# A change to a kernel

A Trainium2 kernel in raw Bass. Each change is traced through the code before it is run; then its result is given, and at the end why.

## The inputs

From the reference program:

~~~python
D_MODEL = 2048
BATCH = 1
SEQ = 256
DEPTH = 1
PLE_DIM = 256
MIX_WIDTH = D_MODEL // 2
CHUNK = 64
EPS = 1e-6
GLA_HEADS = 4
GLA_DK = MIX_WIDTH // 8
GLA_DV = MIX_WIDTH // GLA_HEADS
GLA_LORA = 16
GLA_GATE_NORMALIZER = 16.0
RWKV_HEAD = 64
RWKV_HEADS = MIX_WIDTH // RWKV_HEAD
RWKV_W_LORA = 64
RWKV_A_LORA = 64
RWKV_V_LORA = 32
RWKV_G_LORA = 160
RWKV_GN_EPS = 64e-5
RET_HEADS = 4
RET_DK = MIX_WIDTH // 8
RET_DV = MIX_WIDTH // RET_HEADS
ROPE_BASE = 10000.0
D_FF = 5504
CONV_W = 3
GLA_QK = GLA_HEADS * GLA_DK
GLA_SPLITS = (GLA_QK, 2 * GLA_QK, 2 * GLA_QK + MIX_WIDTH, 2 * GLA_QK + 2 * MIX_WIDTH)
GLA_COLS = 2 * GLA_QK + 2 * MIX_WIDTH + GLA_LORA
RWKV_SPLITS = (MIX_WIDTH, 2 * MIX_WIDTH, 3 * MIX_WIDTH, 3 * MIX_WIDTH + RWKV_W_LORA,
               3 * MIX_WIDTH + RWKV_W_LORA + RWKV_A_LORA)
RWKV_COLS = 3 * MIX_WIDTH + RWKV_W_LORA + RWKV_A_LORA + RWKV_G_LORA
RET_QK = RET_HEADS * RET_DK
RET_SPLITS = (RET_QK, 2 * RET_QK, 2 * RET_QK + MIX_WIDTH)
~~~

The reference program's inputs, by name, type and shape:

~~~text
x: float32 [1, 256, 2048]
p: float32 [1, 1, 256, 256]
positions: int32 [1, 256]
mix_norm: float32 [1, 2048]
w_in: float32 [1, 2048, 15664]
gla_w_decay: float32 [1, 16, 512]
gla_b_decay: float32 [1, 512]
gla_norm: float32 [1, 256]
rwkv_mu: float32 [1, 3360]
rwkv_w0: float32 [1, 1024]
rwkv_w2: float32 [1, 64, 1024]
rwkv_a0: float32 [1, 1024]
rwkv_a2: float32 [1, 64, 1024]
rwkv_g2: float32 [1, 160, 1024]
rwkv_k_k: float32 [1, 1024]
rwkv_k_a: float32 [1, 1024]
rwkv_r_k: float32 [1, 16, 64]
rwkv_ln_w: float32 [1, 1024]
rwkv_ln_b: float32 [1, 1024]
rwkv_v0: float32 [0, 1024]
rwkv_v1: float32 [0, 1024, 32]
rwkv_v2: float32 [0, 32, 1024]
w_br_gla: float32 [1, 1024, 2048]
w_br_rwkv: float32 [1, 1024, 2048]
w_br_ret: float32 [1, 1024, 2048]
w_o: float32 [1, 2048, 2048]
ffn_norm: float32 [1, 2048]
w_up: float32 [1, 2048, 11008]
conv_w: float32 [1, 3, 5504]
conv_b: float32 [1, 5504]
w_down: float32 [1, 5504, 2048]
ple_norm: float32 [1, 2048]
w_ple_gate: float32 [1, 2048, 2048]
w_ple_proj: float32 [1, 256, 2048]
final_norm: float32 [2048]
~~~

## The kernel

This version passes the check below. Parts that the changes do not touch are left out, as marked.

~~~python
import math
from contextlib import ExitStack
import numpy as np
import concourse.bass as bass
from concourse import mybir
F32 = mybir.dt.float32
F32R = mybir.dt.float32r
I32 = mybir.dt.int32
U8 = mybir.dt.uint8
ALU = mybir.AluOpType
ACT = mybir.ActivationFunctionType
P = 128
T = 256
D = 2048
MW = 1024
DFF = 5504
PLE = 256
DT, MT, FT = D // P, MW // P, DFF // P
HEADS = 4
DK = 128
DV = 256
GLA_LORA = 16
RCOLS = 3 * MW + 64 + 64 + 160
GLA0, RWKV0 = 0, 2 * 512 + 2 * MW + GLA_LORA
RET0 = RWKV0 + RCOLS
GATE0 = RET0 + 2 * 512 + 2 * MW
EPS = 1e-6
GN_EPS = 64e-5
C_DECAY = math.exp(-0.5)
CL = 128
NC = T // CL
CH = 1024
RING = 4
_COLS = [("mix", 16), ("ffn", 16), ("ple", 16), ("fin", 16), ("mu", 27), ("w0", 8), ("a0", 8), ("k_k", 8),
         ("k_a", 8), ("r_k", 8), ("ln_w", 8), ("ln_b", 8), ("bdec", 4), ("gnorm", 2), ("cw0", FT), ("cw1", FT),
         ("cw2", FT), ("cb", FT), ("invf", 1), ("pad", 1)]
COL = {}
for _n, _k in _COLS:
    COL[_n] = sum(COL[m][1] for m in COL), _k
NPRM = sum(k for _, k in _COLS)
S_MISC = 0
S_KR = S_MISC + 8
S_QKVG = S_KR + 32
S_V = S_QKVG + 96
S_GB = S_V + 16
S_RW = S_GB + 96
S_O = S_RW + 48
S_UP = S_O + 32
S_DOWN = S_UP + 172
# ... lines 50 to 55 stand in the diff
    KB = 1024
    ctx = ExitStack()
    with ctx:
        def at(name, shape, off, dt=F32):
            return nc.alloc_sbuf_tensor_at(name, shape, dt, offset=off)
        def sem(name):
            return ctx.enter_context(nc.semaphore(name))
        o = FIX
        RAW = at("raw", [P, RING, CH], o); o += 16 * KB
        WH = at("w_hi", [P, RING, CH], o, F32R); o += 16 * KB
        WL = at("w_lo", [P, RING, CH], o, F32R); o += 16 * KB
        HH = at("h_hi", [P, DT, T], o, F32R); o += 16 * KB
        HL = at("h_lo", [P, DT, T], o, F32R); o += 16 * KB
# ... lines 69 to 75 stand in the diff
        U = o
        assert U + 119 * KB <= 229344, U
        def un(name, shape, kb, dt=F32):
            return at(name, shape, U + int(kb * KB), dt)
        EPSC, GNEPSC, RKC = ES[:, MT:MT + 1], ES[:, MT + 1:MT + 2], ES[:, MT + 2:MT + 3]
        IDENT, BLK, ONES, PERM = CST[:, 0, :], CST[:, 1, :], CST[:, 2, :], CST[:, 3, :]
        def prmc(name, k):
            return PRM[:, COL[name][0] + k:COL[name][0] + k + 1]
# ... lines 84 to 90 stand in the diff
        UBUF = un("shift_u", [P, 4, T + 1], 112)
        DBUF = un("shift_d", [P, 4, T], 107)
        LORA = un("lora", [P, 4, MW], 64)
        LG = un("log_a", [P, HEADS, T], 88)
        LT1 = un("log_t1", [P, HEADS, T], 80)
        LT2 = un("log_t2", [P, HEADS, T], 84)
        BR = un("branch", [P, 2, 24, T], 40)
        MD = un("mid_diff", [P, 4], 117)
        T1 = un("t1", [P, 4, T], 96)
        T2 = un("t2", [P, 4, T], 100)
        T3 = un("t3", [P, 4, T], 104)
        T4 = un("t4", [P, 4, T], 108)
        SG = un("sig", [P, 4, T], 112)
        ROW1 = un("one_row", [P, T], 118)
        COS = un("cos", [P, T], 92)
        SIN = un("sin", [P, T], 93)
        RT = un("rope_t", [P, 2, T], 94)
        PI32 = un("pos", [P, T], 104, I32)
        RA = un("angle", [P, T], 105)
        RB = un("angle_b", [P, T], 106)
        RC = un("angle_c", [P, T], 107)
        DM = un("dmask", [P, HEADS, 384], 96)
        SR = un("scores", [P, 2, 384], 102)
        RS4 = un("att_rs", [P, HEADS, T], 92)
        GI = un("gla_inc", [P, HEADS, T], 92)
        GD = un("gla_dec", [P, HEADS, T], 96)
        GSC = un("gla_sc", [P, 2, NC, CL], 100)
        GKT = un("gla_kt", [P, 2, CL], 102)
        GS = un("gla_s", [P, 2, DV], 103)
        GES = un("gla_es", [P, HEADS], 105)
        GMD = un("gla_md", [P, HEADS], 106)
        OP = [un(f"o_parts{b}", [P, 2, MT, T], 48 + 24 * b, F32R) for b in range(2)]
        AR = un("st_ar", [P, NC, 2, CL], 40)
        BP = un("st_b", [P, 2, T], 42)
        KP = un("st_k", [P, 2, T], 44)
        BS = un("st_b_all", [P, T], 46)
        KS = MISC[:, 0, :]
        VS = un("st_v", [P, T], 47)
# ... lines 129 to 132 left out
        TM = un("t_inv", [P, 4, CL], 88)
        ZM = un("t_inv_t", [P, 4, CL], 90)
# ... lines 135 to 162 left out
        PXH = at("p_hi", [P, 2, T], MSK_AT, F32R)
        PXL = at("p_lo", [P, 2, T], MSK_AT + 2 * KB, F32R)
        GP = un("ple_gate", [P, 4, T], 38)
        DP = [ctx.enter_context(nc.psum_tensor(f"dense{s}", [P, 4, T], F32)) for s in range(2)]
        BK = [ctx.enter_context(nc.psum_tensor(f"side{s}", [P, 512], F32)) for s in range(4)]
# ... lines 168 to 187 left out
        lora_mm = sem("lora_mm")
        lora_read = sem("lora_read")
        log_sp = sem("log_sp")
        g_sig = sem("g_sig")
        kk_sq = sem("kk_sq")
        kk_ssq = sem("kk_ssq")
        kk_root = sem("kk_root")
        dec_in = sem("dec_in")
        dec_exp = sem("dec_exp")
        rw_prep = sem("rw_prep")
        pos_loaded = sem("pos_loaded")
        dm_loaded = sem("dm_loaded")
        trig_in = sem("trig_in")
        trig_out = sem("trig_out")
        rope_mm = sem("rope_mm")
        rope_read = sem("rope_read")
        rope_done = sem("rope_done")
        sc_mm = sem("sc_mm")
        sc_read = sem("sc_read")
        ov_mm = sem("ov_mm")
        ov_read = sem("ov_read")
        on_sq = sem("on_sq")
        on_ssq = sem("on_ssq")
        on_root = sem("on_root")
        o_final = sem("o_final")
        op_hi = sem("op_hi")
        op_lo = sem("op_lo")
        gdec_in = sem("gdec_in")
        gdec_exp = sem("gdec_exp")
        gqk = sem("gqk")
        gkt_mm = sem("gkt_mm")
        gkt_read = sem("gkt_read")
        gs_mm = sem("gs_mm")
        gs_read = sem("gs_read")
        zeroed = sem("zeroed")
        staged = sem("staged")
        rk_staged = sem("rk_staged")
        bgram = sem("bgram")
# ... lines 226 to 233 stand in the diff
        p1_read = sem("p1_read")
        delta_mm = sem("delta_mm")
        t_grown = sem("t_grown")
        rhs_mm = sem("rhs_mm")
        rhs_read = sem("rhs_read")
        u_mm = sem("u_mm")
        u_read = sem("u_read")
        s_mm = sem("s_mm")
        s_read = sem("s_read")
        y_mm = sem("y_mm")
        y_read = sem("y_read")
        mean_mm = sem("mean_mm")
        centred = sem("centred")
        var_sq = sem("var_sq")
        var_mm = sem("var_mm")
        var_read = sem("var_read")
        bonus_done = sem("bonus_done")
        merged = sem("merged")
        g2_loaded = sem("g2_loaded")
        g_mm = sem("g_mm")
        g_read = sem("g_read")
        gn_root = sem("gn_root")
        orw = sem("orw")
        orw_lo = sem("orw_lo")
        mg_hi = sem("mg_hi")
        mg_lo = sem("mg_lo")
        x_again = sem("x_again")
        conv_done = sem("conv_done")
        gelu_done = sem("gelu_done")
        act_f = sem("act_f")
        act_hi = sem("act_hi")
        act_lo = sem("act_lo")
        p_loaded = sem("p_loaded")
        p_hi = sem("p_hi")
        p_lo = sem("p_lo")
        p_proj = sem("p_proj")
        ple_sig = sem("ple_sig")
        ple_used = sem("ple_used")
# ... lines 272 to 278 left out
        def mask(k, n):
            return MSK[:, k, :].unsqueeze(1).to_broadcast([P, n, P])
        def half(x, lv, h):
            names = "u " if len(x.shape) == 3 else ""
            v = x.rearrange(f"p {names}(g h m) -> p {names}g h m", h=2, m=2 ** lv)
            return v[:, :, :, h, :] if names else v[:, :, h, :]
        def packed(bank, lv, u=None):
            if u is None:
                return bank[:, 0:2 * P].rearrange("p (u g m) -> p u g m", u=4, m=2 ** lv)
            return bank[:, u * 64:(u + 1) * 64].rearrange("p (g m) -> p g m", m=2 ** lv)
        def half_mask(k, lv, h):
            x = half(MSK[:, k, :], lv, h)
            return x.unsqueeze(1).to_broadcast([P, 4, x.shape[1], x.shape[2]])
        def panel_read(eng, p):
            eng.wait_ge(set_free[p % 2], p // 2 + 2)
        class Steps:
            def __init__(self, eng, s):
                self.eng, self.sem, self.n, self.i, self.per, self.at0 = eng, s, 0, None, 0, 0
            def link(self, ins):
                self.n += 1
                ins.then_inc(self.sem, 1)
                self.eng.wait_ge(self.sem, lin(self.n, self.per, self.i))
            def enter(self, i, per):
                self.i, self.per, self.at0 = i, per, self.n
# ... lines 303 to 322 left out
        def _(pe):
# ... lines 324 to 436 left out
            def gla_scores(hd):
# ... lines 438 to 445 left out
                nc.tensor.transpose(BK[1][:, 0:P], k[:, 0:P], IDENT).then_inc(gkt_mm, 1)
# ... lines 447 to 498 left out
                            panel_read(pe, p - 2)
                            panel_read(pe, p - 1)
                        else:
                            gla_out(c // 2 - 1)
                        gla_scores(c // 2)
                    elif q == 4:
                        gla_state(c // 2)
                    elif (q, c) == (5, 0):
                        gla_out(HEADS - 1)
                    elif (q, c) == (5, 3):
                        head_norm_sum(1)
            for b in range(2):
                for q in range(6 + 2 * b):
                    begin(p)
                    for c in range(8):
                        n = S_QKVG + 48 * b + 8 * q + c
                        if q in (2, 3):
                            chunk_v(n, 0, None, 2 * c, p % 2)
                        else:
                            chunk(n, 0, None, 2 * c, p % 2, h, DT - 1)
                        side(b, q, c)
                    p += 1
            for b in range(2):
                pe.wait_ge(op_lo, b + 1)
                if b == 0:
                    pe.wait_ge(op_lo, 2)
                    pe.wait_ge(zeroed, 8)
                base = S_GB + 48 * b
                with pe.Fori(0, 4) as i:
                    def rank(value, per=1):
                        return lin(per * 4 * b + value, per, i)
                    def grams(which):
                        x, done, banks = ((BP, bgram, (0, 1)), (KP, kgram, (2, 3)))[which]
                        pe.wait_ge(staged, rank(STAGED, STAGED))
                        pe.wait_ge((bonus_done, var_read)[which], rank(1))
                        for c in range(NC):
                            for e in range(2):
                                ins = mm(BK[banks[c]][:, e * 2 * CL:(e + 1) * 2 * CL],
# ... lines 537 to 547 stand in the diff
                            nc.tensor.transpose(BK[2][:, c * P:(c + 1) * P], VS[:, c * CL:(c + 1) * CL], IDENT)
# ... lines 549 to 555 stand in the diff
                            ins = mm(packed(BK[1], lv, u), XT[:, u, :], half(TM[:, u, :], lv, 0), start=(u == 0),
                                     stop=(u == 3), skip_group_check=True)
                        ins.then_inc(p1_mm, 1)
# ... lines 559 to 565 stand in the diff
                        for u in range(4):
                            ins = mm(packed(BK[3], lv, u), P1S[:, u, :], half(ZM[:, u, :], lv, 1), start=(u == 0),
                                     stop=(u == 3), skip_group_check=True)
                        ins.then_inc(delta_mm, 1)
                    def vh(c, e):
                        return VP[:, c, 3 * e, :]
                    def rhs(c):
                        if c == 0:
                            pe.wait_ge(vt_read, rank(1))
                            pe.wait_ge(kgram_read, rank(1))
                        else:
                            pe.wait_ge(s_read, rank(1))
                            mm(BK[0][:, 0:P], AR[:, 1, 0, :], SB[:, :], start=True, stop=False,
                               skip_group_check=True)
                        for e in range(2):
                            ins = mm(BK[0][:, e * 64:(e + 1) * 64], LAK[:, 2 * c + e, :], vh(c, e),
                                     start=(c == 0 and e == 0), stop=(e == 1), skip_group_check=True)
                        ins.then_inc(rhs_mm, 1)
                    def solve(c):
                        pe.wait_ge(rhs_read, rank(c + 1, 2))
                        pe.wait_ge(t_grown, rank(LEVELS - 1, LEVELS - 1))
                        for e in range(2):
                            ins = mm(BK[1][:, e * 64:(e + 1) * 64], ZM[:, 2 * c + e, :], RH[:, e * 64:(e + 1) * 64],
                                     start=(e == 0), stop=(e == 1), skip_group_check=True)
                        ins.then_inc(u_mm, 1)
                    def state():
                        pe.wait_ge(u_read, rank(1, 2))
                        mm(BK[2][:, 0:P], BKT[:, 0, :], UP[:, 0, 0:4:3, :], start=True, stop=False)
                        mm(BK[2][:, 0:P], BKT[:, 1, :], VP[:, 0, 0:4:3, :], start=False, stop=True).then_inc(s_mm, 1)
                    def outputs(c):
                        pe.wait_ge(u_read, rank(c + 1, 2))
                        t = slice(c * CL, (c + 1) * CL)
                        if c == 1:
                            mm(BK[3][:, t], SB[:, :], AR[:, 1, 1, :], start=False, stop=False,
                               skip_group_check=True)
                        for e in range(2):
                            mm(BK[3][:, t], UP[:, c, 2 * e:2 * e + 2, :], GRB[:, 2 * c + e, :], start=(c == 0 and e == 0),
                               stop=False, skip_group_check=True)
                            ins = mm(BK[3][:, t], VP[:, c, 2 * e:2 * e + 2, :], GRK[:, 2 * c + e, :], start=False,
                                     stop=(e == 1), skip_group_check=True)
                        if c == 1:
                            ins.then_inc(y_mm, 1)
                    def means():
                        pe.wait_ge(y_read, rank(1))
                        pe.wait_ge(rk_staged, rank(3, 3))
                        mm(BK[0][:, 0:T], BLK, YS[:, :], start=True, stop=True)
                        mm(BK[1][:, 0:T], BLK, PR[:, :], start=True, stop=True).then_inc(mean_mm, 1)
                    def variances():
                        pe.wait_ge(var_sq, rank(1))
                        mm(BK[2][:, 0:T], BLK, SQS[:, :], start=True, stop=True).then_inc(var_mm, 1)
                    def hop(s):
                        if s == 0:
# ... lines 618 to 628 stand in the diff
                        elif s == 17:
                            solve(0)
                        elif s == 18:
                            state()
                            outputs(0)
                        elif s == 19:
                            rhs(1)
                        elif s == 20:
                            solve(1)
                        elif s == 21:
                            outputs(1)
                        elif s == 22:
                            means()
                        else:
                            variances()
                    begin(p, 2, i)
                    for c in range(8):
                        chunk(base + c, 12, i, 2 * c, p % 2, h, DT - 1, hop=lambda r: hop(2 * c + r))
                    begin(p + 1, 2, i)
                    for c in range(4):
                        chunk(base + 8 + c, 12, i, 2 * c, (p + 1) % 2,
                              lambda k: (OP[b][:, 0, k // 2 + 4 * (k % 2), :], OP[b][:, 1, k // 2 + 4 * (k % 2), :]), MT - 1,
                              hop=lambda r: hop(16 + 2 * c + r))
                p += 8
            pe.wait_ge(g2_loaded, 16)
            pe.wait_ge(var_read, 9)
            pe.wait_ge(bonus_done, 9)
            for q in range(4):
                begin(p)
                for c in range(8):
                    chunk(S_RW + 8 * q + c, 0, None, 2 * c, p % 2, h, DT - 1)
                    if q == 0:
                        if c >= 4:
                            pe.wait_ge(g_read, c - 3)
                        w = slice(c * P, (c + 1) * P)
                        mm(BK[c % 4][:, 0:T], G2[:, 0, w], MISC[:, 1, :], start=True, stop=False)
                        mm(BK[c % 4][:, 0:T], G2[:, 1, w], MISC[:, 2, :], start=False, stop=True).then_inc(g_mm, 1)
                p += 1
            pe.wait_ge(orw_lo, 1)
            with pe.Fori(0, 2) as i:
                for q in range(2):
                    begin(p + q, 2, i)
                    for c in range(4):
                        chunk(S_RW + 32 + 4 * q + c, 8, i, 2 * c, (p + q) % 2,
                              lambda k: (OPR[0][:, k, :], OPR[1][:, k, :]), MT - 1)
            p += 4
            with pe.Fori(0, 2) as i:
                for q in range(2):
                    begin(p + q, 2, i)
                    for c in range(8):
                        group(mg_lo, 0, c)
                        chunk(S_O + 8 * q + c, 16, i, 2 * c, (p + q) % 2, h, DT - 1)
            p += 4
            begin(p)
            for c in range(8):
# ... lines 684 to 727 left out
        def _(act):
            a = nc.scalar.activation
            steps = Steps(act, act_step)
            def hi(n, step=0, i=None):
# ... lines 732 to 735 left out
                a(WH[:, slot, :], RAW[:, slot, :], ACT.Copy).then_inc(hi_ready, 1)
# ... lines 737 to 744 left out
            def h_hi(k, g, sq):
                act.wait_ge(h_ready, 4 * k + g + 1)
                a(HH[:, 4 * g:4 * g + 4, :], sq[:, 4 * g:4 * g + 4, :], ACT.Copy).then_inc(hh_ready, 1)
# ... lines 748 to 763 left out
            a(UBUF[:, 0:3, 1:T + 1], DP[0][:, 0:3, :], ACT.Copy).then_inc(set_free[0], 1)
# ... lines 765 to 772 left out
            with act.Fori(0, 2) as i:
                for q in range(2):
# ... lines 775 to 779 left out
                    a(UBUF[:, :, 1:T + 1], DP[s][:, :, :], ACT.Copy).then_inc(set_free[s], 1)
# ... lines 781 to 793 left out
            def log_sigmoid():
                act.wait_ge(lora_read, 20)
                steps.link(a(LT1[:, :, :], LG[:, :, :], ACT.Abs))
                steps.link(a(LT1[:, :, :], LT1[:, :, :], ACT.Exp, scale=-1.0))
# ... lines 798 to 810 left out
            def o_read(b, hd):
                act.wait_ge(ov_mm, 4 * b + hd + 1)
                bank = BK[3] if b else BK[2 + hd % 2]
                a(BR[:, b, hd:8:4, :], bank[:, :].rearrange("p (e t) -> p e t", e=2), ACT.Copy).then_inc(ov_read, 1)
# ... lines 815 to 822 left out
            def output_hi(b):
                act.wait_ge(o_final, b + 1)
                a(OP[b][:, 0, :, :], BR[:, b, 0:8, :], ACT.Copy).then_inc(op_hi, 1)
            def side(b, q, c):
# ... lines 827 to 843 left out
                else:
# ... lines 845 to 855 left out
                    elif q == 4 and c % 2 == 0:
                        hd = c // 2
                        act.wait_ge(gkt_mm, hd + 1)
                        a(GKT[:, hd % 2, :], BK[1][:, 0:P], ACT.Copy).then_inc(gkt_read, 1)
                        if hd:
                            o_read(1, hd - 1)
                    elif q == 4:
# ... lines 863 to 865 left out
                        a(GS[:, hd % 2, :], BK[2][:, 0:DV], ACT.Copy, scale=GES[:, hd:hd + 1]).then_inc(gs_read, 1)
                    elif (q, c) == (5, 0):
                        o_read(1, 3)
                        head_squares(1)
                    elif (q, c) == (5, 3):
                        head_roots(1)
                    elif (q, c) == (6, 3):
                        output_hi(1)
            for b in range(2):
                for q in range(6 + 2 * b):
                    s = p % 2
                    for c in range(8):
                        tick(S_QKVG + 48 * b + 8 * q + c)
                        side(b, q, c)
                    panel_end(S_QKVG + 48 * b + 8 * q + 7)
                    if q < 2:
                        a(BR[:, b, 4 * q:4 * q + 4, :], DP[s][:, :, :], ACT.Copy).then_inc(set_free[s], 1)
                    elif q < 4:
                        for t in range(2):
                            lo_t = 8 + 4 * t + 2 * (q - 2)
                            ins = a(BR[:, b, lo_t:lo_t + 2, :], DP[s][:, 2 * t:2 * t + 2, :], ACT.Copy)
                        ins.then_inc(set_free[s], 1)
                    elif q < 6:
                        if q == 4:
                            act.wait_ge(shift_out, 5)
                        else:
                            panel_read(act, p - 1)
                        a(SG[:, :, :], DP[s][:, :, :], ACT.Sigmoid).then_inc(g_sig, 1)
                    else:
                        act.wait_ge(shift_out, q)
                        a(UBUF[:, :, 1:T + 1], DP[s][:, :, :], ACT.Copy).then_inc(set_free[s], 1)
                    p += 1
            act.wait_ge(shift_out, 8)
            for b in range(2):
                base = S_GB + 48 * b
                with act.Fori(0, 4) as i:
                    def rank(value, per=1):
                        return lin(per * 4 * b + value, per, i)
# ... lines 904 to 911 stand in the diff
                            a(BKT[:, :, :].rearrange("p a b -> p (a b)"), BK[2][:, 2 * P:], ACT.Copy)\
                                .then_inc(vt_read, 1)
                        elif 2 <= k < 8:
                            act.wait_ge(p1_mm, rank(k - 1, LEVELS - 1))
                            a(half(P1S[:, :, :], k - 1, 0), packed(BK[1], k - 1), ACT.Copy).then_inc(p1_read, 1)
                        elif k in (8, 9):
                            act.wait_ge(rhs_mm, rank(k - 7, 2))
                            a(RH[:, :], BK[0][:, 0:P], ACT.Copy).then_inc(rhs_read, 1)
                        if k in (8, 10):
                            c = (k - 8) // 2
                            act.wait_ge(u_mm, rank(c + 1, 2))
                            a(UP[:, c, 0:4:3, :], BK[1][:, 0:P].rearrange("p (e q) -> p e q", e=2), ACT.Copy)\
                                .then_inc(u_read, 1)
                        if k == 10:
                            act.wait_ge(y_mm, rank(2))
                            a(YS[:, :], BK[3][:, 0:T], ACT.Copy).then_inc(y_read, 1)
                        if k == 11:
                            act.wait_ge(centred, rank(1))
                            a(SQS[:, :], KRV[:, bass.ds(MT + 4 * b + i, 1), :].rearrange("p a b -> p (a b)"),
                              ACT.Square).then_inc(var_sq, 1)
                            act.wait_ge(var_mm, rank(1))
                            a(RWA[:, bass.ds(4 * b + i, 1), :].rearrange("p a b -> p (a b)"), BK[2][:, 0:T],
                              ACT.Copy).then_inc(var_read, 1)
                        if k == 7:
                            panel_end(base + 7, 12, i)
                            if b == 0:
                                a(MG[:, bass.ds(4 * i, 4), :], DP[p % 2][:, :, :], ACT.Sigmoid)\
                                    .then_inc(set_free[p % 2], 1)
                            else:
                                act.wait_ge(merged, lin(1, 1, i))
                                a(GT1[:, :, :], DP[p % 2][:, :, :], ACT.Sigmoid).then_inc(set_free[p % 2], 1)
                p += 8
            act.wait_ge(var_read, 9)
            a(RT8[:, :, :], RWA[:, :, :], ACT.Sqrt, scale=1.0 / 64, bias=GNEPSC).then_inc(gn_root, 1)
            act.wait_ge(merged, 5)
            for q in range(4):
                for c in range(8):
                    tick(S_RW + 8 * q + c)
                    if q == 0:
                        act.wait_ge(g_mm, c + 1)
                        a(GG[:, c, :], BK[c % 4][:, 0:T], ACT.Copy).then_inc(g_read, 1)
                    elif (q, c) == (1, 2):
                        act.wait_ge(orw, 1)
                        a(OPR[0][:, :, :], KRV[:, MT:2 * MT, :], ACT.Copy).then_inc(orw, 1)
# ... lines 956 to 958 left out
            for q in range(4):
# ... lines 960 to 962 left out
                a(HH[:, 4 * q:4 * q + 4, :], MG[:, 4 * q:4 * q + 4, :], ACT.Copy).then_inc(mg_hi, 1)
# ... lines 964 to 978 left out
            def act_high(w, i, pc):
# ... lines 980 to 982 left out
                a(AH[:, bass.ds(tile, tiles), :], AV[:, 0:tiles, :], ACT.Copy).then_inc(act_hi, 1)
# ... lines 984 to 1007 left out
            for q in range(4):
                for c in range(22):
# ... lines 1010 to 1014 left out
                    elif (q, c) == (0, 14):
                        act.wait_ge(p_loaded, 16)
                        a(PXH[:, :, :], PX[:, :, :], ACT.Copy).then_inc(p_hi, 1)
# ... lines 1018 to 1023 left out
            for q in range(4):
# ... lines 1025 to 1031 left out
                a(PG[:, 4 * q:4 * q + 4, :], DP[p % 2][:, :, :], ACT.Copy).then_inc(set_free[p % 2], 1)
# ... lines 1033 to 1052 left out
        def _(dve):
            v = nc.vector
            steps = Steps(dve, dve_step)
            link = steps.link
# ... lines 1057 to 1083 left out
            def residual(p, q, gain):
# ... lines 1085 to 1087 left out
                at = COL[gain][0] + 4 * q
                v.tensor_tensor(SQ[:, t, :], XR[:, t, :], bcast(PRM[:, at:at + 4], T), ALU.mult).then_inc(h_ready, 1)
# ... lines 1090 to 1113 left out
            c2 = float(np.float32(two_pi - c1) - np.float32(two_pi - c1) % np.float32(2.0 ** -19))
# ... lines 1115 to 1131 left out
            with dve.Fori(0, 2) as i:
                steps.enter(i, 2)
# ... lines 1134 to 1139 left out
            steps.leave(2)
            p += 4
            def prepare(b, step):
                t = slice(4 * b, 4 * b + 4)
                kx, rx, ax, bx = KRV[:, t, :], KRV[:, MT + 4 * b:MT + 4 * b + 4, :], RWA[:, t, :], RWB[:, t, :]
                def chan(name):
                    at = COL[name][0] + 4 * b
                    return bcast(PRM[:, at:at + 4], T)
# ... lines 1148 to 1201 left out
            def gla_mask(hd):
# ... lines 1203 to 1206 left out
                v.copy_predicated(GSC[:, hd % 2, :, :], mask(1, 2), BK[0][:, 0:T].rearrange("p (c t) -> p c t", c=2))\
# ... lines 1208 to 1255 left out
                        gi = GI[:, :, :].rearrange("p m (c t) -> p (m c) t", c=NC)
                        v.tensor_tensor(GD[:, :, :].rearrange("p m (c t) -> p (m c) t", c=NC), gi,
                                        gi[:, :, 63:64].to_broadcast([P, HEADS * NC, CL]), ALU.subtract)
                        v.tensor_tensor(GMD[:, :], GI[:, :, 191:192].rearrange("p a b -> p (a b)"),
                                        GI[:, :, 63:64].rearrange("p a b -> p (a b)"), ALU.subtract)\
                            .then_inc(gdec_in, 1)
                    elif (q, c) == (2, 6):
                        dve.wait_ge(gdec_exp, 3)
                        v.scalar_tensor_tensor(out=BR[:, 1, 0:4, :], in0=BR[:, 1, 0:4, :], scalar=DK ** -0.5,
                                               in1=GI[:, :, :], op0=ALU.mult, op1=ALU.mult)
                    elif (q, c) == (2, 7):
                        v.tensor_tensor(BR[:, 1, 4:8, :], BR[:, 1, 4:8, :], GD[:, :, :], ALU.mult).then_inc(gqk, 1)
                        link(v.memset(GSC[:, :, :, :], 0.0))
                    elif q == 4 and c % 2 == 0:
                        gla_mask(c // 2)
                    elif (q, c) == (5, 3):
                        head_recip(1)
                    elif (q, c) == (6, 1):
                        head_scale(1)
                    elif (q, c) == (6, 5):
                        output_lo(1)
            for b in range(2):
                for q in range(6 + 2 * b):
                    s = p % 2
                    for c in range(8):
                        tick(S_QKVG + 48 * b + 8 * q + c)
                        side(b, q, c)
                    if q in (4, 5):
                        dve.wait_ge(g_sig, 2 * b + q - 3)
                        v.tensor_tensor(BR[:, b, 4 * q:4 * q + 4, :], DP[s][:, :, :], SG[:, :, :], ALU.mult)\
                            .then_inc(set_free[s], 1)
                    if (b, q) == (1, 5):
                        panel_read(dve, p)
                        v.memset(UBUF[:, :, 0:1], 0.0).then_inc(shift_out, 1)
                    if q >= 6:
                        shift(p, s, lambda m: KRV[:, 2 * MT + 4 * (q - 6) + m, :],
                              lambda m: prmc("mu", 2 * MT + 4 * (q - 6) + m))
                    p += 1
            count_reg = dve.alloc_register("count")
# ... lines 1295 to 1301 stand in the diff
                        return x[:, bass.ds(k0 + 4 * b + i, 1), :].rearrange("p a b -> p (a b)")
                    def masked_wait(s, count):
                        dve.reg_mov(count_reg, count)
                        dve.wait_ge(masks_set, 1)
                        dve.wait_ge(s, count_reg)
                    for k in range(12):
                        if k == 0:
                            masked_wait(bgram, rank(1))
                            for c in range(NC):
                                g = BK[c][:, :].rearrange("p (e x t) -> p e x t", e=2, x=2)
                                u = slice(2 * c, 2 * c + 2)
                                v.copy_predicated(XT[:, u, :], mask(0, 2), g[:, :, 0, :])
# ... lines 1314 to 1326 stand in the diff
                                w = slice(64 * e, 64 * e + 64)
                                ins = v.tensor_scalar(SB[w, w], BK[2][w, w], ES[w, bass.ds(4 * b + i, 1)], None,
                                                      ALU.mult)
                            ins.then_inc(s_read, 1)
                        tick(base + k, 12, i)
                        if k == 0:
                            masked_wait(kgram, rank(1))
                            for c in range(NC):
                                g = BK[2 + c][:, :].rearrange("p (e x t) -> p e x t", e=2, x=2)
                                u = slice(2 * c, 2 * c + 2)
                                v.copy_predicated(LAK[:, u, :], mask(0, 2), g[:, :, 0, :])
                                ins = v.copy_predicated(GRK[:, u, :], mask(1, 2), g[:, :, 1, :])
                            ins.then_inc(kgram_read, 1)
                        if k == 11:
                            dve.wait_ge(mean_mm, rank(2))
                            v.scalar_tensor_tensor(out=pair(KRV, MT), in0=BK[0][:, 0:T], scalar=-1.0 / 64,
                                                   in1=YS[:, :], op0=ALU.mult, op1=ALU.add).then_inc(centred, 1)
                            v.tensor_tensor(pair(KRV, 2 * MT), BK[1][:, 0:T], pair(KRV, 2 * MT), ALU.mult)\
                                .then_inc(bonus_done, 1)
                            s = (p + 1) % 2
                            dve.wait_ge(chunk_done, lin(base + 12, 12, i))
                            mg = MG[:, bass.ds(4 * i, 4), :]
                            if b == 0:
                                v.tensor_tensor(mg, DP[s][:, :, :], mg, ALU.mult).then_inc(set_free[s], 1)
                            else:
                                v.tensor_tensor(GT1[:, :, :], DP[s][:, :, :], GT1[:, :, :], ALU.mult)\
                                    .then_inc(set_free[s], 1)
                                dve.wait_ge(set_free[s], lin((p + 1) // 2 + 2, 1, i))
                                v.tensor_tensor(mg, mg, GT1[:, :, :], ALU.add).then_inc(merged, 1)
                steps.leave(4)
                p += 8
            y = KRV[:, MT:2 * MT, :]
            for q in range(4):
                for c in range(8):
                    tick(S_RW + 8 * q + c)
                    if q == 0 and c < 4:
                        dve.wait_ge(gn_root, 1)
                        link(v.reciprocal(RT8[:, 2 * c:2 * c + 2, :], RT8[:, 2 * c:2 * c + 2, :]))
                    elif (q, c) == (0, 4):
# ... lines 1366 to 1438 left out
            with dve.Fori(0, 10) as i:
                steps.enter(i, 8)
# ... lines 1441 to 1449 left out
            steps.leave(10)
# ... lines 1451 to 1505 left out
        def _(pool):
# ... lines 1507 to 1509 left out
            pool.dma_start(MSKI[:, :, :], masks).then_inc(prm_loaded[2], 16)
            pool.wait_ge(prm_loaded[2], 16)
            g.tensor_copy(MSK[:, :, :], MSKI[:, :, :]).then_inc(masks_set, 1)
# ... lines 1513 to 1524 left out
            for b in range(2):
                pool.wait_ge(shift_out, 7 + b)
                with pool.Fori(0, 4) as i:
                    def rank(value, per=1):
                        return lin(per * 4 * b + value, per, i)
# ... lines 1530 to 1544 left out
                    g.tensor_copy(ZM[:, :, :], IDENT.unsqueeze(1).to_broadcast([P, 4, P])).then_inc(staged, 1)
# ... lines 1546 to 1562 left out
def _layout(inputs):
    f = lambda k: np.asarray(inputs[k])[0]
    def rows(w, cols):
        w = w[:, cols]
        kt = -(-w.shape[0] // (2 * P)) * 2
        full = np.zeros((kt * P, 512), np.float32)
# ... lines 1569 to 1574 left out
    parts = [rows(np.concatenate([w[:, sl(RWKV0 + 3 * MW, 288)], w[:, sl(RWKV0 - GLA_LORA, GLA_LORA)]], 1),
# ... lines 1576 to 1581 left out
    for gate, br in ((2, "w_br_ret"), (0, "w_br_gla")):
        for j in range(4):
            parts += [rows(w, sl(GATE0 + gate * D + 512 * j, 512)), rows(f(br), sl(512 * j, 512))]
    parts += [rows(w, sl(GATE0 + D + 512 * j, 512)) for j in range(4)]
    parts += [rows(f("w_br_rwkv"), sl(512 * j, 512)) for j in range(4)]
    parts += [rows(wo, sl(512 * j, 512)) for j in range(4)]
    for j in range(21):
        parts.append(rows(np.concatenate([up[:, sl(256 * j, 256)], up[:, sl(DFF + 256 * j, 256)]], 1), slice(None)))
    last = np.concatenate([up[:, sl(256 * 21, P)], up[:, sl(DFF + 256 * 21, P)]], 1)
    parts.append(last.reshape(4, 4, P, 256).transpose(0, 2, 1, 3).reshape(4, P, CH))
    parts += [rows(down, sl(512 * j, 512)) for j in range(4)]
    parts += [rows(f("w_ple_proj"), sl(512 * j, 512)) for j in range(4)]
    parts += [rows(f("w_ple_gate"), sl(512 * j, 512)) for j in range(4)]
    stream = np.concatenate(parts, 0)
    def col(x, n):
        x = np.asarray(x).reshape(-1)
        full = np.zeros(n * P, np.float32)
        full[:x.size] = x
        return full.reshape(n, P).T
    mu = f("rwkv_mu")
    mu = np.concatenate([mu[MW:2 * MW], mu[:MW], mu[2 * MW:]])
    invf = (np.float32(10000.0) ** (-np.arange(0, DK, 2, dtype=np.float32) / np.float32(DK))).astype(np.float32)
    cw = f("conv_w")
    cols = dict(mix=f("mix_norm"), ffn=f("ffn_norm"), ple=f("ple_norm"), fin=inputs["final_norm"], mu=mu,
                w0=f("rwkv_w0"), a0=f("rwkv_a0"), k_k=f("rwkv_k_k"), k_a=f("rwkv_k_a"), r_k=f("rwkv_r_k"),
                ln_w=f("rwkv_ln_w"), ln_b=f("rwkv_ln_b"), bdec=f("gla_b_decay"), gnorm=f("gla_norm"), cw0=cw[0],
                cw1=cw[1], cw2=cw[2], cb=f("conv_b"), invf=np.concatenate([invf, invf]), pad=np.zeros(1, np.float32))
    prm = np.concatenate([col(cols[n], k) for n, k in _COLS], 1)
    lora = np.zeros((P, 5, MW), np.float32)
    lora[0:64, 0] = f("rwkv_w2")
    lora[64:128, 1] = f("rwkv_a2")
    lora[32:48, 2, 0:512] = f("gla_w_decay")
    g2 = f("rwkv_g2")
    lora[:, 3] = g2[0:P]
    lora[0:32, 4] = g2[P:]
    a, b = np.arange(P)[:, None], np.arange(P)[None, :]
    const = np.zeros((P, 4, P), np.float32)
    const[:, 0] = a == b
# ... lines 1620 to 1634 stand in the diff
    dmask = np.concatenate([dm, dm[:, :, 0:P]], 2).astype(np.float32)
    def chan(x, n):
        return np.asarray(x).T.reshape(n, P, T).transpose(1, 0, 2)
    return dict(stream=stream, xT=chan(inputs["x"][0], DT), prm=prm, const=const, masks=masks, dmask=dmask,
                pos=np.broadcast_to(np.asarray(inputs["positions"]).reshape(1, T), (P, T)), lora=lora,
                pT=chan(f("p")[0], 2))
def kernel(**inputs):
    import concourse.bacc as bacc
    from concourse.bass_utils import run_bass_kernel_spmd
    nc = bacc.Bacc("TRN2", target_bir_lowering=False, num_devices=1)
    arrays, args = {}, []
    for name, x in _layout(inputs).items():
        x = np.ascontiguousarray(x)
        arrays[f"in_{name}"] = x
        args.append(nc.dram_tensor(f"in_{name}", x.shape, mybir.dt.from_np(x.dtype), kind="ExternalInput").ap())
    out = nc.dram_tensor("out", (P, DT, T), F32, kind="ExternalOutput").ap()
    bass_hybrid_block(nc, *args, out)
    got = run_bass_kernel_spmd(nc, [arrays], core_ids=[0]).results[0]["out"]
    return np.ascontiguousarray(got.transpose(2, 1, 0).reshape(1, T, D))
~~~

## The check

Each version is built for the chip and then run in the instruction-level simulator with its race detector on. The run must end, and the outputs must be finite and agree with the reference within bounds. A version can fail by a data race, a semaphore race, a deadlock, NaN or inf, wrong values, a read of memory that it has not written, or a refusal by the build. The simulator fills memory that was never written with NaN and refuses most reads of bytes that still belong to an earlier tile. The race detector takes semaphore waits and drains, with what follows from them, as order. Queue order serves between TensorE's matmuls and transposes, except in the row-tile case below; on another engine it does not order a compute instruction's write after an earlier compute instruction's read, whatever the distance. It also counts as data races, when nothing orders them, two engines on one PSUM bank and 32-partition quadrant, reads included; two matmuls from different row tiles of one tiling mode into one bank and quadrant; and two Pool instructions in which different Q7 cores both read or both write the same 16 partitions, the cores being counted from each operand's start partition. A wait on an engine's compute instruction covers its earlier compute instructions. Most reads of SBUF or PSUM bytes last written under another tensor's name are refused, padding included.

## Change 1, to the kernel above

~~~diff
--- before.py
+++ after.py
@@ -50,6 +50,7 @@
 S_PLE = S_DOWN + 88
 N_CHUNK = S_PLE + 36
 LEVELS = 7
+IN_SQUARE = 4
 STAGED = 8
 def bass_hybrid_block(nc, stream, xT, prm, const, masks, dmask, pos, lora, pT, outT):
     FIX = 16512
@@ -69,7 +70,7 @@
         PRM = at("prm", [P, NPRM], o); o += (NPRM * 4 + 31) // 32 * 32
         CST = at("const", [P, 4, P], o); o += 2048
         MSK_AT = o
-        MSK = at("masks", [P, 14, P], o, U8); o += 1792
+        MSK = at("masks", [P, 10, P], o, U8); o += 1792
         MISC = at("misc", [P, 3, T], o); o += 3072
         ES = at("state_scale", [P, MT + 3], o); o += 64
         o = (o + 31) // 32 * 32
@@ -84,7 +85,7 @@
         RWA = un("rw_a", [P, MT, T], 0)
         RWB = un("rw_b", [P, MT, T], 8)
         KRV = un("rw_krv", [P, 3 * MT, T], 16)
-        MSKI = un("masks_int", [P, 14, P], 0, I32)
+        MSKI = un("masks_int", [P, 10, P], 0, I32)
         X0 = un("x_in", [P, DT, T], 88)
         SQ0 = un("sq_in", [P, DT, T], 64)
         RSTD = un("rstd_in", [P, T], 60)
@@ -226,8 +227,7 @@
         kgram = sem("kgram")
         bgram_read = sem("bgram_read")
         kgram_read = sem("kgram_read")
-        t0_mm = sem("t0_mm")
-        t0_read = sem("t0_read")
+        t_start = sem("t_start")
         vt_mm = sem("vt_mm")
         vt_read = sem("vt_read")
         p1_mm = sem("p1_mm")
@@ -537,11 +537,6 @@
                                          x[:, e, c * CL:(c + 1) * CL], AR[:, c, :, :], start=(e == 0),
                                          stop=(e == 1), skip_group_check=True)
                         ins.then_inc(done, 1)
-                    def first_t():
-                        pe.wait_ge(bgram_read, rank(1))
-                        for u in range(4):
-                            ins = nc.tensor.transpose(BK[0][:, u * P:(u + 1) * P], ZM[:, u, :], IDENT)
-                        ins.then_inc(t0_mm, 1)
                     def tokens():
                         pe.wait_ge(kgram_read, rank(1))
                         for c in range(NC):
@@ -549,7 +544,7 @@
                         nc.tensor.transpose(BK[2][:, 2 * P:3 * P], BS[:, 0:CL], IDENT)
                         nc.tensor.transpose(BK[2][:, 3 * P:4 * P], KS[:, 0:CL], IDENT).then_inc(vt_mm, 1)
                     def grow_a(lv):
-                        pe.wait_ge(t0_read, rank(1))
+                        pe.wait_ge(t_start, rank(1))
                         if lv > 1:
                             pe.wait_ge(t_grown, rank(lv - 1, LEVELS - 1))
                         for u in range(4):
@@ -559,7 +554,7 @@
                     def grow_b(lv):
                         pe.wait_ge(p1_read, rank(lv, LEVELS - 1))
                         pe.wait_ge(vt_read, rank(1))
-                        if lv < LEVELS - 1:
+                        if lv == IN_SQUARE + 1:
                             for u in range(4):
                                 mm(packed(BK[2], lv, u), ZM[:, u, :], half(P1S[:, u, :], lv, 0), start=(u == 0),
                                    stop=(u == 3), skip_group_check=True)
@@ -618,11 +613,9 @@
                             grams(0)
                         elif s == 1:
                             grams(1)
-                        elif s == 2:
-                            first_t()
                         elif s == 3:
                             tokens()
-                        elif s < 16:
+                        elif 4 <= s < 16:
                             (grow_a, grow_b)[s % 2]((s - 4) // 2 + 1)
                         elif s == 16:
                             rhs(0)
@@ -904,8 +897,6 @@
                     for k in range(12):
                         tick(base + k, 12, i)
                         if k == 1:
-                            act.wait_ge(t0_mm, rank(1))
-                            a(TM[:, :, :].rearrange("p a b -> p (a b)"), BK[0][:, :], ACT.Copy).then_inc(t0_read, 1)
                             act.wait_ge(vt_mm, rank(2))
                             a(VP[:, :, 0:4:3, :], BK[2][:, 0:2 * P].rearrange("p (c e q) -> p c e q", c=2, e=2),
                               ACT.Copy)
@@ -1295,7 +1286,7 @@
             for b in range(2):
                 base = S_GB + 48 * b
                 with dve.Fori(0, 4) as i:
-                    steps.enter(i, 0)
+                    steps.enter(i, IN_SQUARE)
                     def rank(value, per=1):
                         return lin(per * 4 * b + value, per, i)
                     def pair(x, k0):
@@ -1314,13 +1305,19 @@
                                 v.copy_predicated(ZM[:, u, :], mask(2, 2), g[:, :, 0, :])
                                 ins = v.copy_predicated(GRB[:, u, :], mask(1, 2), g[:, :, 1, :])
                             ins.then_inc(bgram_read, 1)
+                            dve.wait_ge(bgram_read, rank(1))
+                            v.transpose(TM[:, :, :], ZM[:, :, :]).then_inc(t_start, 1)
                         if 2 <= k < 8:
                             lv = k - 1
                             masked_wait(delta_mm, rank(lv, LEVELS - 1))
-                            if lv < LEVELS - 1:
-                                v.copy_predicated(half(TM[:, :, :], lv, 0), half_mask(8 + lv, lv, 0), packed(BK[2], lv))
-                            v.copy_predicated(half(ZM[:, :, :], lv, 1), half_mask(2 + lv, lv, 1), packed(BK[3], lv))\
-                                .then_inc(t_grown, 1)
+                            if lv == IN_SQUARE + 1:
+                                v.copy_predicated(half(TM[:, :, :], lv, 0), half_mask(9, lv, 0), packed(BK[2], lv))
+                            z = v.copy_predicated(half(ZM[:, :, :], lv, 1), half_mask(2 + lv, lv, 1),
+                                                  packed(BK[3], lv))
+                            if lv <= IN_SQUARE:
+                                link(z)
+                                z = v.transpose(TM[:, :, :], ZM[:, :, :])
+                            z.then_inc(t_grown, 1)
                         if k == 9:
                             dve.wait_ge(s_mm, rank(1))
                             for e in range(2):
@@ -1620,15 +1617,15 @@
     const[:, 1] = a // 64 == b // 64
     const[:, 2] = 1.0
     const[:, 3] = np.where(a == (b + 64) % P, np.where(b < 64, -1.0, 1.0), 0.0)
-    masks = np.zeros((P, 14, P), np.int32)
+    masks = np.zeros((P, 10, P), np.int32)
     masks[:, 0] = a < b
     masks[:, 1] = a <= b
     for lv in range(LEVELS):
         m = 2 ** lv
         same = a // (2 * m) == b // (2 * m)
         masks[:, 2 + lv] = same & (a % (2 * m) < m) & (b % (2 * m) >= m)
-        if 1 <= lv < LEVELS - 1:
-            masks[:, 8 + lv] = same & (a % (2 * m) >= m) & (b % (2 * m) < m)
+        if lv == IN_SQUARE + 1:
+            masks[:, 9] = masks[:, 2 + lv].T
     gamma = 1.0 - 2.0 ** (-5.0 - np.arange(HEADS))
     diff = np.arange(T)[None, :] - a
     dm = np.stack([np.where(diff >= 0, gm ** np.maximum(diff, 0), 0.0) * DK ** -0.5 for gm in gamma], 1)
~~~

### Trace

1. The hunks, in the diff's order.
   - `IN_SQUARE = 4` is a new constant.
   - `MSK` and `MSKI` go from 14 masks to 10; the offset step of 1792 bytes stays.
   - Semaphores `t0_mm` and `t0_read` go; `t_start` comes.
   - PE: `first_t` (transposes of `ZM` into `BK[0]`) is removed.
   - PE: `grow_a` waits on `t_start` instead of `t0_read`.
   - PE: `grow_b` writes `BK[2]` only at `lv == 5`, not at levels 1 to 5.
   - PE: `hop` loses its `s == 2` arm, and `s < 16` becomes `4 <= s < 16`.
   - ScalarE: the wait on `t0_mm` and the copy `BK[0]` to `TM` go.
   - VectorE: `steps.enter(i, 4)`, a `v.transpose` of `ZM` into `TM` at k = 0 and at levels 1 to 4, and a new level-5 arm with mask 9.
   - Host: mask array of 10, with mask 9 a transposed mask.

2. Masks. The loop over `LEVELS` = 7 fills indices 2 to 8, then 9 at lv = 5 as `masks[:, 7].T`. The old mask 13 was the same predicate with a and b exchanged, so the content is equal. The readers are `half_mask(2 + lv, ...)` up to 8, `half_mask(9, ...)` and `mask(0..2, ...)`, all below 10. `MSK` takes 10 x 128 = 1280 bytes of the 1792 kept. `MSKI` shrinks at the same start. Closed.

3. Can a Vector transpose stand in for the full one? The Trainium skill's Vector page says that this transpose works on independent 32x32 blocks, not on 128x128. `ZM` starts as the identity from Pool. At k = 0 mask 2 adds entries inside 2x2 blocks. Levels 1 to 4 use m = 2, 4, 8, 16, so `same` confines the new entries to blocks of at most 2m = 32. Everything outside the diagonal 32x32 blocks is zero, and the blockwise transpose equals the full one. At lv = 5 the 64-wide blocks begin; there the matmul into `BK[2]` and mask 9 update `TM`. Level 6 reads `half(TM, 6, 0)` after level 5's `t_grown`. `TM` and `ZM` are fp32 in SBUF, with 128 partitions and 4 x 128 columns, all multiples of 32. The values hold.

4. Order on VectorE. At k = 0, `copy_predicated(ZM...)` comes before `.then_inc(bgram_read, 1)` on `GRB`, the last instruction; `dve.wait_ge(bgram_read, rank(1))` then covers the earlier ones, and the transpose follows. At levels 1 to 4, `link(z)` increments `dve_step` and waits for it before the transpose. That gives 4 links per trip, agreeing with `enter(i, IN_SQUARE)`. `t_grown` still rises once per level, 6 per trip, as `rank(..., LEVELS - 1)` expects. The transposes of levels 1 to 4 overwrite `TM` after PE's reads: `delta_mm` is on a later PE instruction than `grow_a`'s matmuls, and `masked_wait(delta_mm, ...)` covers them. Closed.

5. Banks. `grow_a(1)` writes `BK[1]` and `rhs(0)` later writes `BK[0]`. Their readers at k = 0 are VectorE's bgram copies, earlier on that queue than the transpose that raises `t_start`. `grow_a`'s `pe.wait_ge(t_start, rank(1))` covers both. `BK[2]` at level 5 comes after `vt_read`, and its bytes are fresh with `start=(u == 0)`. The later users of `BK[2]` come after `t_grown` through `solve`. Closed.

6. ScalarE at k = 1: the removed wait on `t0_mm` leaves `act.wait_ge(vt_mm, rank(2))`, which guards `VP` and `BKT`. No surviving printed line waits on `t0_mm` or `t0_read`. Closed.

7. The `hop` chain. After the change its arms are `s == 0`, `s == 1`, `s == 3`, `4 <= s < 16`, `s == 16`, then 17 to 22, and last `else: variances()`. The callers pass `hop(2 * c + r)` for c = 0 to 7 and `hop(16 + 2 * c + r)` for c = 0 to 3. Is s = 2 still called? It is c = 1, r = 0, and the old arm there issued `first_t`, without which ScalarE would have waited on `t0_mm` for ever. The body of `chunk` is left out, but the passing code needed that call. So s = 2 is reached and no arm names it. Does the bound in `4 <= s < 16` make it empty? It keeps s = 2 out of `grow_a`, yet the chain goes on: 16 to 22 all fail, and s = 2 falls into `else`, that is `variances()`.

8. Following it in trip i = 0, b = 0. PE runs `grams(0)` and `grams(1)` in chunk 0, then in chunk 1 meets `pe.wait_ge(var_sq, rank(1))`. The increment is ScalarE's at k = 11, `ACT.Square).then_inc(var_sq, 1)`, behind `act.wait_ge(centred, rank(1))`. `centred` is raised by VectorE at k = 11, behind `dve.wait_ge(mean_mm, rank(2))`. `mean_mm` is raised in `means()`, PE's s = 22, later on the same queue.

9. Could `var_sq` already stand high enough? Some semaphores carry an extra count, as `var_read` is awaited at 9 after 8 trips. For `var_sq`, though, the wait at s = 23 must order ScalarE's write of `SQS` before PE's read in the same trip with `rank(1)`; an extra count would leave that read unordered in the passing version. So the count is zero at the first trip. `mean_mm`'s `rank(2)` needs this trip's increment for the same reason: VectorE reads the means from `BK[0]` right after it. The cycle is PE, VectorE, ScalarE, PE.

10. Does another fault come earlier? Steps 2 to 6 leave no race or unwritten read before s = 2; bgram and kgram reach VectorE, and the transpose to `TM` runs. Afterwards PE stands, so `tokens` and `grow_a` are never issued, ScalarE sticks at `vt_mm`, and VectorE at a later tick or `delta_mm`.

11. Weighing. The new transpose, its masks and its waits close. The missing arm for s = 2 sends PE into `variances()` in the first trip, on every schedule, waiting for an increment that depends on its own later instructions. The remaining uncertainty is whether the build accepts the 3-D fp32 Vector transpose; the Trainium skill gives nothing against it. The forecast is a deadlock.

Verdict before the run: it deadlocks (chance of passing: 4 in 100).

### Result

The version deadlocked.

~~~text
DeadlockException: Deadlock detected!
simulate(): machine quiescent with 43 timeline(s) still parked — deadlock:
  core 0 I-11505: parked on SemWait { wait: SyncWait { sync_type: semaphore, id: 175, ant_name: Some("delta_mm"), wait_mode: sem_ge_reg, wait_value: None, wait_reg: Some("DVE_count") }, receive_overhead_ns: 7 }
  core 0 I-12883: parked on SemWait { wait: SyncWait { sync_type: semaphore, id: 105, ant_name: Some("lo_ready"), wait_mode: sem_ge_reg, wait_value: None, wait_reg: Some("SP_tmp_170") }, receive_overhead_ns: 0 }
  core 0 I-12984: parked on SemWait { wait: SyncWait { sync_type: semaphore, id: 171, ant_name: Some("vt_mm"), wait_mode: sem_ge_reg, wait_value: None, wait_reg: Some("Pool_tmp_12716") }, receive_overhead_ns: 8 }
  core 0 I-3499: parked on SemWait { wait: SyncWait { sync_type: semaphore, id: 187, ant_name: Some("var_sq"), wait_mode: sem_ge_reg, wait_value: None, wait_reg: Some("PE_tmp_3458") }, receive_overhead_ns: 29 }
[cut]
~~~

## Trying a fix

Steps 7 and 8 found this fault: the message parks I-3499 on `var_sq` with a PE register, `PE_tmp_3458`, the wait in `variances()` reached by s = 2. `vt_mm` and `delta_mm` starve behind it. The repair must give s = 2 an empty arm.

~~~diff
--- before.py
+++ after.py
@@ -614,4 +614,6 @@
                         elif s == 1:
                             grams(1)
+                        elif s == 2:
+                            pass
                         elif s == 3:
                             tokens()
~~~

With the empty arm, s = 2 issues nothing and `variances()` keeps its one call at s = 23, so PE reaches `tokens`. What was hidden now runs: 4 links per trip against `enter(i, IN_SQUARE)`, blockwise transposes up to level 4, and mask 9 at level 5. Each transpose's read of `ZM` is ordered before the next write through `t_start` or `t_grown`, PE and `delta_mm`. The left-out users of `TM` and the aliased bytes at 88 KB remain a small risk. Chance of passing: 90 in 100.

The patched version passed the check.

The run confirms that s = 2 needs only an empty arm, and that the program then ends with right values; the patched version was not run on a chip. The patch cures the fault, adds no wait and gives up no part of the change. Bounding the closing `else:` to s = 23 is another place to mend. The forecast's risk over left-out users of `TM` did not show in this check.

## Why change 1 failed

The rule is that a wait can be met only if no increment it needs, directly or through the waits of other engines, stands behind it on the same queue. It comes from in-order issue on PE and the Trainium skill's page on hangs, which lists an unsatisfiable set of semaphore waits as a cause. In the kernel before the change, `first_t()` held s = 2, so only 23 reached the `else:`. A chip would hang too (not run): the cycle is in the program.

The trace in hindsight. The forecast was right. Step 7 decided it by following s = 2 through the chain to `else`, and step 8 closed the cycle. Step 7 rested on the left-out body of `chunk` for s = 2 being called; the parked `var_sq` wait on PE confirms it. Step 9 inferred the zero count of `var_sq` from the order that the passing version needs, since some lines are left out; the parked wait agrees. Step 10 left open whether VectorE would stick at "a later tick or `delta_mm`"; the message shows `delta_mm`. The printed `vt_mm` wait uses a Pool register, so the printed part of the message does not show the ScalarE wait that step 10 names. The doubt over the 3-D Vector transpose in step 11 is settled for this check, since the patched version keeps it and passes; a chip run is not shown.

To carry over. When an arm is removed from an index dispatch that ends in a bare `else`, run every index the callers still pass through the new chain, and see which waits and other instructions the fallen-through arm issues.
